# A change to a kernel

A Trainium2 kernel in Tile for eight cores. Each change is traced through the code before it is run; then its result is given, and at the end why.

## The inputs

From the reference program:

~~~python
D_MODEL = 1024
BATCH = 1
SEQ = 512
DEPTH = 1
CHUNK = 64
HEAD_DIM = 64
N_FOX_HEADS = D_MODEL // (2 * HEAD_DIM)
N_SB_HEADS = D_MODEL // (2 * HEAD_DIM)
N_HEADS = N_FOX_HEADS + N_SB_HEADS
D_FOX = N_FOX_HEADS * HEAD_DIM
D_SB = N_SB_HEADS * HEAD_DIM
D_MIX = D_FOX + D_SB
QBLOCK = 128
N_EXPERTS = 16
N_GROUPS = 4
EXPERTS_PER_GROUP = N_EXPERTS // N_GROUPS
TOP_K = 2
D_EXPERT = D_MODEL
EXPERT_BLOCK = 128
DEEPNORM_ALPHA = (2 * DEPTH) ** 0.25
DEEPNORM_BETA = (8 * DEPTH) ** -0.25
LN_EPS = 1e-5
RMS_EPS = 1e-6
N_MOD = 6
SPLIT_POINTS = (D_FOX, 2 * D_FOX, 3 * D_FOX, 4 * D_FOX, 4 * D_FOX + N_FOX_HEADS,
                4 * D_FOX + N_FOX_HEADS + D_SB, 4 * D_FOX + N_FOX_HEADS + 2 * D_SB)
N_IN = 4 * D_FOX + N_FOX_HEADS + 3 * D_SB
kernel_name = "hybrid_fox_stickbreak_grouped_moe_deepnorm"
_drawn_inputs = setup_float32
def setup_float32(seed: int = 0) -> dict:
    key = jax.random.key(0)
    ks = jax.random.split(key, 18)
    f32 = jnp.float32
    nrm = lambda k, shape, s: jax.random.normal(k, shape, f32) * s
    col_scale = jnp.concatenate([jnp.ones((2 * D_FOX,), f32), jnp.full((D_FOX,), DEEPNORM_BETA, f32),
                                 jnp.ones((D_FOX + N_FOX_HEADS + 2 * D_SB,), f32),
                                 jnp.full((D_SB,), DEEPNORM_BETA, f32)])
    return {
        "x": nrm(ks[0], (BATCH, SEQ, D_MODEL), 1.0),
        "c": nrm(ks[1], (BATCH, D_MODEL), 1.0),
        "w_mod": nrm(ks[2], (DEPTH, D_MODEL, N_MOD * D_MODEL), 0.5 * D_MODEL ** -0.5),
        "b_mod": nrm(ks[3], (DEPTH, N_MOD * D_MODEL), 0.02),
        "w_in": nrm(ks[4], (DEPTH, D_MODEL, N_IN), D_MODEL ** -0.5) * col_scale,
        "b_forget": jax.random.uniform(ks[5], (DEPTH, N_FOX_HEADS), f32, 1.0, 5.0),
        "out_norm_g": 1.0 + nrm(ks[6], (DEPTH, D_MIX), 0.02),
        "w_out": nrm(ks[7], (DEPTH, D_MIX, D_MODEL), D_MIX ** -0.5 * DEEPNORM_BETA),
        "ln1_g": 1.0 + nrm(ks[8], (DEPTH, D_MODEL), 0.02),
        "ln1_b": nrm(ks[9], (DEPTH, D_MODEL), 0.02),
        "w_router": nrm(ks[10], (D_MODEL, N_EXPERTS), D_MODEL ** -0.5),
        "b_router": nrm(ks[11], (N_EXPERTS,), 0.01),
        "w_gate": nrm(ks[12], (DEPTH, N_EXPERTS, D_MODEL, D_EXPERT), D_MODEL ** -0.5),
        "w_up": nrm(ks[13], (DEPTH, N_EXPERTS, D_MODEL, D_EXPERT), D_MODEL ** -0.5 * DEEPNORM_BETA),
        "w_down": nrm(ks[14], (DEPTH, N_EXPERTS, D_EXPERT, D_MODEL), D_EXPERT ** -0.5 * DEEPNORM_BETA),
        "ln2_g": 1.0 + nrm(ks[15], (DEPTH, D_MODEL), 0.02),
        "ln2_b": nrm(ks[16], (DEPTH, D_MODEL), 0.02),
    }
def setup_float32(seed=0):
    import zlib
    import numpy as np
    out = dict(_drawn_inputs(seed))
    spreads = {}
    factors = {'out_norm_g': 4.424, 'ln2_g': 2.874, 'ln2_b': 2.858}
    for name, (base, spread) in spreads.items():
        noise = np.random.default_rng([zlib.crc32(name.encode()), seed]).standard_normal(out[name].shape)
        drawn = base * np.exp(spread * noise) if base else spread * noise
        out[name] = __import__('jax').numpy.asarray(drawn.astype(out[name].dtype))
    for name, factor in factors.items():
        out[name] = (out[name] * factor).astype(out[name].dtype)
    return out
def setup_inputs():
    return {k: jnp.asarray(v).astype(jnp.bfloat16) for k, v in setup_float32(0).items()}
~~~

## The kernel

This version passes the check below. Parts that the changes do not touch are left out, as marked.

~~~python
from concourse import mybir
import concourse.bass as bass
from concourse.kernels.custom_comms import mesh
from concourse.dve_ops import TENSOR_MUL_SAT
bf = mybir.dt.bfloat16
f32 = mybir.dt.float32
f16 = mybir.dt.float16
ACT = mybir.ActivationFunctionType
ALU = mybir.AluOpType
AX = mybir.AxisListType
G8 = [list(range(8))]
ALPHA = 2.0 ** 0.25
NEG = -1.0e30
BIG = 3.0e38
i32 = mybir.dt.int32
u32 = mybir.dt.uint32
SYNC = mybir.DependencyInfo(mybir.DependencyClass.Sync, mybir.DependencyReason.DATA)
def input_shard_spec():
    c8 = ("core_a", "core_b", "hbm")
    return {
        "w_gate": (None, None, None, c8),
        "w_up": (None, None, None, c8),
        "w_down": (None, None, c8, None),
    }
def kernel(tc, ins, outs):
# ... lines 26 to 28 left out
    I = {k: ins[k] for k in ins}
    with tc.sbuf_pool(name="sb", bufs=1) as sb:
        early = tc.sbuf_pool(name="early", bufs=1)
        eb = early.__enter__()
        EARLY = {"cT", "wm1", "wm2", "bm1", "bm2", "xs", "wqk", "wv", "bfg", "uT", "qT", "kT", "vv", "gt", "lf", "m1", "m1all", "m2", "m2all", "perm", "pmask",
# ... lines 34 to 37 left out
        def T(shape, dt, name):
            return (eb0 if name in EARLY0 else eb if name in EARLY else sb).tile(shape, dt, name=name)
# ... lines 40 to 69 left out
        late, cost = [], []
        def ld(c, out, in_, eng=q):
            late.append(eng.dma_start(out=out, in_=in_))
            cost.append(c)
# ... lines 74 to 84 left out
        for g in range(4):
            for e in range(4 * g, 4 * g + 4):
                for t, nm in ((wg, "w_gate"), (wu, "w_up")):
                    moe.append((0.79, t[:, e], I[nm][0, e].rearrange("(p k) n -> p k n", k=8)))
            for e in range(4 * g, 4 * g + 4):
                moe.append((0.79, wd[:, e], I["w_down"][0, e]))
        ld(0.03, ong[0:64], I["out_norm_g"][0, ds(pid * 64, 64)].rearrange("(p o) -> p o", o=1))
        ld(0.03, ong[64:128], I["out_norm_g"][0, ds(pid * 64 + 512, 64)].rearrange("(p o) -> p o", o=1))
# ... lines 93 to 113 left out
        for n in range(len(late)):
            r = sum(n >= b for b in runs)
            win_us = 6.4 if r == 0 else 3.3
            lo = 0 if r == 0 else runs[r - 1]
            tot, m = 0.0, n
            while m >= lo and tot + cost[m] <= win_us:
                tot += cost[m]
                m -= 1
            if m < lo:
                gates[r].append(late[n])
            else:
                tc.add_manual_dep(late[n].ins, late[m].ins.name, SYNC, reason="pace")
        first = gates[0]
        def open_gate(lst, ins):
            for d in lst:
                tc.add_manual_dep(d.ins, ins.ins.name, SYNC, reason="pace")
        gp = nc.gpsimd
        onesb = T([128, 128], bf, "onesb")
        nones = T([128, 128], bf, "nones")
# ... lines 133 to 143 left out
        def warm(ps_tile, n, after=None):
            for _ in range(n):
                mm = nc.tensor.matmul(ps_tile[:], wz[:, 0:128], wz[:], start=True, stop=True, skip_group_check=True)
                if after is not None:
                    tc.add_manual_dep(mm.ins, after.ins.name, SYNC, reason="keep the PE clock up")
                    after = None
        gp.affine_select(idb[:], onesb[:], pattern=[[1, 128]], compare_op=ALU.is_equal, fill=0.0, base=0, channel_multiplier=-1)
        nc.vector.tensor_copy(idh[:], idb[:])
# ... lines 152 to 155 left out
        cs = T([128, 8], f16, "cs")
        nc.scalar.activation(sc1[:], cT[:], ACT.Exp, scale=-1.0)
        nc.vector.tensor_scalar(sc1[:], sc1[:], 1.0, None, ALU.add)
        nc.vector.reciprocal(sc1[:], sc1[:])
        nc.vector.tensor_tensor(cs[:], cT[:], sc1[:], ALU.mult)
# ... lines 161 to 171 left out
        FB = T([128, 512], f32, "FB")
# ... lines 173 to 183 left out
        gall = sb.tile([128, 4, 32], f32, name="gall")
        x1all = sb.tile([128, 4, 1024], f16, name="x1all")
        xh = sb.tile([128, 4, 512], bf, name="xh")
        cctx = tc.collective(replica_groups=G8, shared_outs=[m1all[:], m2all[:], a2r[:], x1all[:], gall[:], xh[:]], sems=6)
        cc = cctx.__enter__()
        bcast = cc.remote_dma_broadcast_einops
        with tc.psum_pool(name="ps0", bufs=1) as ps, tc.manual_schedule(engines={mybir.EngineType.PE, mybir.EngineType.Activation}):
            def bank(nm, shape, dt=f32, bufs=1):
                return ps.tile(shape, dt, name=nm, bufs=bufs)
            def xpose(k, px, js):
                for j in js:
                    nc.tensor.transpose(px[:, j * 128:(j + 1) * 128], xs[:, j, k * 128:(k + 1) * 128], idb[:])
            pxs = []
            warm(bank("pl", [128, 512], f32, 2), 5)
            for k in range(5):
                nm = ("z0", "z1", "z2", "pv", "pv")[k]
                pxs.append(bank(nm, [128, 512], bf, 2 if nm == "pv" else 1))
                xpose(k, pxs[k], (0, 1))
            warm(bank("pl", [128, 512], f32, 2), 1)
            p1 = bank("of", [128, 2])
            for j in range(2):
                for k in range(8):
# ... lines 206 to 211 left out
            sca = T([128, 8], f32, "sca")
            nc.vector.tensor_scalar(sca[:], m1all[:, 4:8, :].rearrange("p r j -> p (r j)"), 1.0, None, ALU.add)
            warm(bank("pl", [128, 512], f32, 2), 3)
            for k in range(5):
                xpose(k, pxs[k], (2, 3))
            for k in range(8):
                if k >= 5:
                    pxs.append(bank(("z0", "z1", "z2")[k - 5], [128, 512], bf))
                    xpose(k, pxs[k], range(4))
                if k % 3 == 1:
                    nc.scalar.activation(uT[:, k, :], pxs[k][:], ACT.Identity, bias=m1all[:, k // 2, k % 2:k % 2 + 1], scale=sca[:, k:k + 1])
                else:
                    nc.vector.tensor_scalar(uT[:, k, :], pxs[k][:], sca[:, k:k + 1], m1all[:, k // 2, k % 2:k % 2 + 1], ALU.mult, ALU.add)
            nc.scalar.preload_act_table_set("softplus")
# ... lines 226 to 229 left out
            for k in range(8):
                nc.tensor.matmul(pk[:], wqk[:, k, 128:256], uT[:, k, :], start=(k == 0), stop=(k == 7))
            nc.scalar.activation(qT[:], pq[:], ACT.Copy, scale=0.125)
            kev = nc.vector.tensor_copy(kT[:, 0:256], pk[:, 0:256])
            nc.scalar.activation(kT[:, 256:512], pk[:, 256:512], ACT.Copy)
            with tc.issue_after(kev.ins):
                nc.vector.tensor_scalar(nbf[:], bfg[:], -1.0, None, ALU.mult)
            with tc.issue_after(kev.ins):
                nc.gpsimd.tensor_copy(ongf[:], ong[:])
            pf = bank("of", [128, 512])
            for k in range(8):
                nc.tensor.matmul(pf[:], wv[:, k, 192:193].to_broadcast([128, 128]), uT[:, k, :], start=(k == 0), stop=(k == 7))
            lfb = T([128, 512], f32, "lfb")
            nc.scalar.activation(lfb[:], pf[:], ACT.Softplus, bias=nbf[:], scale=-1.0)
            nc.vector.tensor_tensor_scan(FB[:], lfb[:], wz[:], 0.0, ALU.add, ALU.add)
            pz = []
            for j in range(4):
                L = 512 - j * 128
                z = (bank(f"z{j}", [128, 512]) if j < 3 else bank("pv", [128, 512], f32, 2))[:, 0:L]
                pz.append(z)
                nc.tensor.matmul(z[:, 0:128], idb[:], msb[:], start=True, stop=False, skip_group_check=True)
                nc.tensor.matmul(z, kT[64:128, j * 128:(j + 1) * 128], qT[64:128, j * 128:512], start=False, stop=True, skip_group_check=True)
                nc.scalar.activation(spT[:, j, j * 128:], z, ACT.Softplus)
            nc.scalar.preload_act_table_set("natural_log_exp_and_others")
            def vproj(j):
                pv = bank("pv", [128, 2, 192], f32, 2)
                for i in range(2):
                    for k in range(8):
                        nc.tensor.matmul(pv[:, i, :], uT[:, k, (2 * j + i) * 128:(2 * j + i + 1) * 128], wv[:, k, 0:192], start=(k == 0), stop=(k == 7), skip_group_check=True)
                nc.vector.tensor_copy(vv[:, 2 * j:2 * j + 2, :], pv[:])
            actx = tc.sbuf_pool(name="at", bufs=2)
            at = actx.__enter__()
            def fox_qk(i):
                L = (i + 1) * 128
                pl = bank("pl", [128, 512], f32, 2)
                nc.tensor.matmul(pl[:, i * 128:L], idb[:], mfox[:], start=True, stop=False, skip_group_check=True)
                nc.tensor.matmul(pl[:, 0:L], qT[0:64, i * 128:L], kT[0:64, 0:L], start=False, stop=True, skip_group_check=True)
                nm = at.tile([128, 1], f32, name="nm", bufs=4)
                lg = at.tile([128, 512], f32, name="lg")
                nc.vector.tensor_tensor_reduce(out=lg[:, 0:L], in0=pl[:, 0:L], in1=FB[:, 0:L], scale=-1.0, scalar=BIG, op0=ALU.add, op1=ALU.min, accum_out=nm[:])
                P = at.tile([128, L], f16, name=f"P{i}", bufs=1)
                sl = i
                nc.scalar.activation(P[:, 0:L], lg[:, 0:L], ACT.Exp, bias=nm[:], scale=-1.0, accum_out=smf[:, sl:sl + 1])
                return P
            def fox_t(i, P):
                L = (i + 1) * 128
                pt = bank("pv", [128, 512], f16, 2)
                for j in range(i + 1):
                    nc.tensor.transpose(pt[:, j * 128:(j + 1) * 128], P[:, j * 128:(j + 1) * 128], idh[:])
                PT = at.tile([128, 512], f16, name="PT")
                nc.vector.tensor_copy(PT[:, 0:L], pt[:, 0:L])
                return PT
            def fox_m(i, PT):
                for j in range(i + 1):
                    nc.tensor.matmul(of[:, i, :], PT[:, j * 128:(j + 1) * 128], vv[:, j, 0:64], start=(j == 0), stop=(j == i), skip_group_check=True)
            def sb_acc(j):
                L = 512 - j * 128
                z = pz[j]
                for j2 in range(j, 4):
                    nc.tensor.matmul(z[:, (j2 - j) * 128:L], ntri[:] if j2 == j else nones[:], spT[:, j2, j2 * 128:], start=False, stop=True, skip_group_check=True)
                nc.scalar.activation(wT[:, j, j * 128:], z, ACT.Exp)
            P0 = fox_qk(0)
# ... lines 292 to 299 left out
            sb_acc(0)
            of = bank("of", [128, 4, 64])
            gx = vv[:, :, 128:192]
            nc.scalar.activation(gt[:], gx, ACT.Exp, scale=-1.0)
            nc.scalar.activation(gt[:], gt[:], ACT.Ln, bias=1.0)
            nc.scalar.activation(gt[:], gt[:], ACT.Exp, scale=-1.0)
            T0 = fox_t(0, P0)
            T1 = fox_t(1, P1)
# ... lines 308 to 330 left out
            nc.vector.tensor_reduce(ss8[:, 4:8], sq8[:, 4:8, :], AX.X, ALU.add)
            nc.scalar.activation(sq8[:, 0:4, :], of[:], ACT.Square)
            nc.vector.tensor_reduce(ss8[:, 0:4], sq8[:, 0:4, :], AX.X, ALU.add)
            tadd = nc.vector.tensor_tensor(tt8[:], tt8[:], ss8[:], ALU.add)
            nc.scalar.activation(tt8[:], tt8[:], ACT.Ln, scale=1.0 / 64)
            nc.scalar.activation(rs8[:, :, 0], tt8[:], ACT.Exp, scale=-0.5)
            with tc.issue_after(tadd.ins):
                nc.vector.tensor_tensor(gt[:], of[:], gt[:], ALU.mult)
            nc.vector.tensor_tensor(Oa[:, :, 0:64], gt[:], rs8[:, 0:4, :].to_broadcast([128, 4, 64]), ALU.mult)
            for i in range(4):
                nc.scalar.activation(Oa[:, i, 64:128], os_[:, i, :], ACT.Copy, scale=rs8[:, 4 + i, :])
            for i in range(4):
                nc.tensor.transpose(pot[:, i * 128:(i + 1) * 128], Oa[:, i, :], idh[:])
            warm(wpl, 4)
            open_gate(gates[1], nc.vector.tensor_scalar(a2f, pot[:], ongf[:], None, ALU.mult))
            actx.__exit__(None, None, None)
        early0.__exit__(None, None, None)
        inca = bcast(a2r[:], a2a[:], remote_sem=cc.sems[2], rearrange="R p S f -> S p R f")
        cc.wait_inc(cc.sems[1], incm, acquire=[m2all[:]])
        cc.wait_inc(cc.sems[2], inca, acquire=[a2r[:]])
        lb = sb
        gown = eb.tile([64, 32], f32, name="gown")
        nc.vector.memset(gown[:, 21:32], 0.0)
        eps = eb.tile([128, 1], f32, name="eps")
        eps2 = lb.tile([128, 1], f32, name="eps2")
        nc.vector.memset(eps[:], 1e-5)
        nc.vector.memset(eps2[:], 1e-5 / ALPHA ** 2)
        stri = lb.tile([128, 128], f16, name="stri")
        ones1 = lb.tile([128, 128], f16, name="ones1")
        iot = lb.tile([128, 512], f16, name="iot")
        toki = lb.tile([128, 4], i32, name="toki")
        tokr = lb.tile([128, 4], i32, name="tokr")
        tok = lb.tile([128, 4], f16, name="tok")
        esel = lb.tile([4, 4, 128], f16, name="esel")
        ones4 = lb.tile([4, 4, 128], f16, name="ones4")
        bmf = eb.tile([128, 128], f32, name="bmf")
        idf = eb.tile([128, 128], f32, name="idf")
        onek = lb.tile([128, 128], f16, name="onek")
        zer = lb.tile([128, 16], f32, name="zer")
# ... lines 370 to 373 left out
        gp.affine_select(stri[:], ones1[:], pattern=[[-1, 128]], compare_op=ALU.is_ge, fill=0.0, base=0, channel_multiplier=1)
        nc.vector.tensor_scalar(stri[:], stri[:], -1.0, None, ALU.mult)
        gp.iota(iot[:], pattern=[[1, 512]], base=0, channel_multiplier=0, allow_small_or_imprecise_dtypes=True)
        gp.iota(toki[:], pattern=[[16, 4]], base=0, channel_multiplier=1)
        gp.iota(tokr[:], pattern=[[0, 4]], base=0, channel_multiplier=1)
        nc.vector.tensor_scalar(tokr[:], tokr[:], 4, None, ALU.logical_shift_right)
        nc.vector.tensor_scalar(tokr[:], tokr[:], 48, None, ALU.mult)
        nc.vector.tensor_tensor(tok[:], toki[:], tokr[:], ALU.add)
        gp.affine_select(esel[:], ones4[:], pattern=[[1, 4], [0, 128]], compare_op=ALU.is_equal, fill=0.0, base=0, channel_multiplier=-1)
        nc.vector.tensor_copy(idf[:], idb[:])
        nc.vector.tensor_tensor(bmf[:, 0:64], idf[:, 0:64], idf[:, 64:128], ALU.add)
        nc.vector.tensor_scalar(bmf[:, 0:64], bmf[:, 0:64], 1.0 / 1024, None, ALU.mult)
        nc.vector.tensor_copy(bmf[:, 64:128], bmf[:, 0:64])
        xow = lb.tile([128, 4, 64], f16, name="xow")
        osc = lb.tile([64, 2], f32, name="osc")
        eown = eb.tile([128, 1, 16], f32, name="eown")
        nc.vector.tensor_copy(eown[:, 0, :], idf[:, ds(pid * 16, 16)])
        onef = eb.tile([128, 1], f32, name="onef")
        nc.vector.memset(onef[:], 1.0)
        gfc = lb.tile([128, 8], f32, name="gfc")
        shp = lb.tile([128, 8], f32, name="shp")
        scp = lb.tile([128, 8], f32, name="scp")
        one1 = eb.tile([128, 1], f32, name="one1")
        nc.vector.memset(one1[:], 1.0)
        onep = eb.tile([128, 128], f16, name="onep")
# ... lines 399 to 405 left out
        with tc.psum_pool(name="ps3", bufs=1) as ps, tc.sbuf_pool(name="lt", bufs=1) as lt, tc.manual_schedule(engines={mybir.EngineType.PE}):
            x1 = lt.tile([128, 512], f16, name="x1")
            u2own = lt.tile([128, 8, 64], f16, name="u2own")
            gab = lt.tile([128, 512], f32, name="gab")
            mrs = m2all[:].rearrange("p r j -> p (r j)")
            msp = lt.tile([128, 2, 32], f16, name="msp")
            nc.vector.tensor_copy(msp[:, 0, :], mrs)
            nc.vector.tensor_tensor(msp[:, 1, :], mrs, msp[:, 0, :], ALU.subtract)
            pga = ps.tile([128, 512], f32, name="pga")
            for k in range(8):
                h, j = k // 4, k % 4
                for t in range(2):
                    nc.tensor.matmul(pga[h * 64:h * 64 + 64, j * 128:(j + 1) * 128], msp[:, t, k:k + 1].to_broadcast([128, 64]), idh[:], start=(j == 0 and t == 0), stop=(j == 3 and t == 1), skip_group_check=True)
            nc.scalar.activation(gab[:], pga[:], ACT.Identity, bias=one1[:])
            r1 = lt.tile([128, 512], f32, name="r1")
            py = ps.tile([128, 512], f32, name="py")
# ... lines 422 to 425 left out
            ppm = ps.tile([128, 8, 16], f32, name="ppm")
# ... lines 427 to 429 left out
            pms = lt.tile([128, 2, 8, 8], f32, name="pms")
            for t in range(2):
                nc.vector.tensor_tensor(pms[:, t], ppm[:, :, 8 * t:8 * t + 8], pmask[:].to_broadcast([128, 8, 8]), ALU.mult)
            nc.vector.tensor_reduce(shp[:], pms[:, 0], AX.X, ALU.add)
            nc.vector.tensor_reduce(scp[:], pms[:, 1], AX.X, ALU.add)
            nc.vector.tensor_scalar(scp[:], scp[:], 1.0, None, ALU.add)
            bsp = lt.tile([128, 8], f32, name="bsp")
            nc.vector.tensor_tensor(bsp[:], ln1p[:, 1, :], scp[:], ALU.mult)
            nc.vector.tensor_tensor(shp[:], shp[:], bsp[:], ALU.add)
            nc.vector.tensor_tensor(scp[:], scp[:], ln1p[:, 0, :], ALU.mult)
            shf = lt.tile([128, 8], f32, name="shf")
            l1f = lb.tile([128, 2, 8, 1], f32, name="l1f")
            nc.vector.tensor_copy(l1f[:, :, :, 0], ln1c[:])
            scf = T([128, 8], f32, "scf")
            nc.vector.tensor_scalar(scf[:], mrs[:, 16:24], 1.0, None, ALU.add)
            nc.vector.tensor_tensor(shf[:], l1f[:, 1, :, 0], scf[:], ALU.mult)
            nc.vector.tensor_tensor(shf[:], shf[:], mrs[:, 8:16], ALU.add)
            nc.vector.tensor_tensor(scf[:], scf[:], l1f[:, 0, :, 0], ALU.mult)
            nc.vector.tensor_scalar(gfc[:], mrs[:, 24:32], 1.0, 1.0 / ALPHA, ALU.add, ALU.mult)
            wrs = lt.tile([128, 8, 2, 16], f16, name="wrs")
            wrf = lt.tile([128, 8, 16], f32, name="wrf")
            wrb = lt.tile([128, 8, 16], f32, name="wrb")
# ... lines 452 to 456 left out
            lgt = ps.tile([64, 16], f32, name="plg")
            for k in range(8):
                nc.tensor.matmul(lgt[:], shf[:, k:k + 1].to_broadcast([128, 64]), wrb[:, k, :], start=(k == 0), stop=False)
            pm = lt.tile([64, 5], f32, name="pm")
            nc.vector.memset(pm[:, 0:1], 0.0)
            mxt = lt.tile([64, 8], f32, name="mxt")
            nc.vector.memset(mxt[:], 1.0e38)
            mv = lt.tile([128, 2], f32, name="mv")
            mv2 = lt.tile([128, 2], f32, name="mv2")
            rstd = lt.tile([128, 1], f32, name="rstd")
            nmr = lt.tile([128, 1], f32, name="nmr")
            sqj = lt.tile([128, 512], f32, name="sqj")
# ... lines 469 to 471 left out
            pmv = ps.tile([128, 2], f32, name="pmv")
# ... lines 473 to 476 left out
            nc.scalar.activation(rstd[:], mv2[:, 1:2], ACT.Ln)
            nc.scalar.activation(rstd[:], rstd[:], ACT.Exp, scale=-0.5)
            open_gate(gates[2], nc.vector.tensor_scalar(x1[:], r1[:], mv2[:, 0:1], rstd[:], ALU.subtract, ALU.mult))
            inc = 0
# ... lines 481 to 483 left out
            pxt = ps.tile([128, 2, 4, 64], f16, name="pxt")
# ... lines 485 to 491 left out
            sow = lt.tile([128, 2, 4, 16], f32, name="sow")
            for t, v in enumerate((scp, shp)):
                nc.vector.tensor_tensor(sow[:, t], v[:].rearrange("p (k o) -> p k o", o=1)[:, 4:8].to_broadcast([128, 4, 16]), eown[:].to_broadcast([128, 4, 16]), ALU.mult)
            pso = ps.tile([64, 2], f32, name="pso")
            for t in range(2):
                nc.tensor.matmul(pso[:, t:t + 1], sow[:, t].rearrange("p k a -> p (k a)"), onef[:], start=True, stop=True, skip_group_check=True)
            nc.vector.tensor_copy(osc[:], pso[:])
            warm(py, 11)
            nmx = lt.tile([64, 1], f32, name="nmx")
            pr = lt.tile([64, 16], f32, name="pr")
            sm = lt.tile([64, 1], f32, name="sm")
            nc.vector.tensor_reduce(nmx[:], lgt[:], AX.X, ALU.max, negate=True)
            nc.scalar.activation(pr[:], lgt[:], ACT.Exp, bias=nmx[:], accum_out=sm[:])
            nc.vector.reciprocal(sm[:], sm[:])
            sel = lt.tile([64, 4, 4], f32, name="sel")
            sl = sel[:].rearrange("p a b -> p (a b)")
            nc.vector.scalar_tensor_tensor(sl, pr[:], sm[:], br[:], ALU.mult, ALU.add)
            pp = lt.tile([64, 4, 6], f32, name="pp")
# ... lines 510 to 512 left out
            gs = lt.tile([64, 4], f32, name="gs")
            nc.vector.tensor_reduce(gs[:], pp[:], AX.X, ALU.max)
            gm = lt.tile([64, 1], f32, name="gm")
            nc.vector.tensor_reduce(gm[:], gs[:], AX.X, ALU.max)
            eq = lt.tile([64, 4], f32, name="eq")
            nc.vector.tensor_scalar(eq[:], gs[:], gm[:], -NEG, ALU.is_equal, ALU.mult)
            nc.vector.tensor_tensor_scan(pm[:, 1:5], eq[:], eq[:], 0.0, ALU.max, ALU.max)
            Mb = lt.tile([64, 4, 1], f32, name="Mb")
            nc.vector.tensor_tensor(Mb[:, :, 0], pm[:, 1:5], pm[:, 0:4], ALU.subtract)
            selm = lt.tile([64, 4, 4], f32, name="selm")
            nc.vector.scalar_tensor_tensor(selm[:], Mb[:].to_broadcast([64, 4, 4]), NEG, sel[:], ALU.add, ALU.add)
            nc.vector.tensor_scalar(gown[:, 16:20], Mb[:, :, 0], 0.0, None, ALU.is_gt)
            mx = lt.tile([64, 8], f32, name="mx")
            sf = selm[:].rearrange("p a b -> p (a b)")
            nc.vector.max(mx[:], sf)
            nc.vector.tensor_copy(mxt[:, 0:2], mx[:, 0:2])
            rp = lt.tile([64, 16], f32, name="rp")
# ... lines 530 to 535 left out
            cc.wait_inc(cc.sems[3], inc, acquire=[x1all[:]])
            cc.wait_inc(cc.sems[4], inc2, acquire=[gall[:]])
            nc.vector.tensor_copy(xow[:].rearrange("p j (k a) -> p j k a", a=16), x1all[:, :, ds(pid * 128, 128)].rearrange("p j (a k) -> p j k a", k=8)[:, :, 4:8, :])
        early.__exit__(None, None, None)
        with tc.psum_pool(name="ps4", bufs=1) as ps, tc.sbuf_pool(name="mo", bufs=1) as mo, tc.manual_schedule(engines={mybir.EngineType.PE}):
            PG = [ps.tile([128, 512], f32, name=f"pg{i}") for i in range(2)]
            PU = [ps.tile([128, 512], f32, name=f"pu{i}") for i in range(2)]
            PY = [ps.tile([128, 512], f32, name=f"py{i}") for i in range(2)]
            xsT = mo.tile([128, 8, 1024], bf, name="xsT")
            GB = mo.tile([128, 4, 1024], bf, name="GB")
            CW = (5, 3)
            ych = [mo.tile([128, 1024, CW[h]], bf, name=f"y{h}") for h in range(2)]
            Mh = mo.tile([128, 4, 4], f16, name="Mh")
            evg = nc.vector.tensor_copy(Mh[:], gall[:, :, 16:20].rearrange("p j g -> p g j"))
            pc = ps.tile([128, 2, 16], f32, name="mi")
            nc.tensor.matmul(pc[:, 0, :], ones1[:], Mh[:].rearrange("p g j -> p (g j)"), start=True, stop=True, skip_group_check=True)
            nc.tensor.matmul(pc[:, 1, :], stri[:], Mh[:].rearrange("p g j -> p (g j)"), start=False, stop=True, skip_group_check=True)
            warm(PY[0], 5)
            incl = mo.tile([128, 16], f32, name="incl")
            nc.vector.tensor_tensor_scan(incl[:], pc[:, 0, :], zer[:], 0.0, ALU.add, ALU.add)
            ctl = mo.tile([1, 8], i32, name="ctl")
            pt_ = mo.tile([128, 4, 4], f32, name="pt_")
            nc.vector.tensor_tensor(pt_[:].rearrange("p g j -> p (g j)"), pc[:, 1, :], incl[:], ALU.add)
            nc.vector.tensor_tensor(pt_[:], pt_[:], Mh[:], ALU.mult)
            pos = mo.tile([128, 4], f32, name="pos")
            nc.vector.tensor_reduce(pos[:], pt_[:].rearrange("p g j -> p j g"), AX.X, ALU.add)
            P = mo.tile([128, 4, 512], f16, name="P")
            for j in range(4):
                lastP = nc.vector.tensor_scalar(P[:, j, :], iot[:], pos[:, j:j + 1], None, ALU.is_equal)
            ev = incl[0:1, :].rearrange("p (g j) -> p g j", j=4)[:, :, 3]
            nc.vector.tensor_copy(ctl[:, 4:8], ev)
            cn = mo.tile([1, 4], f32, name="cn")
            nc.vector.tensor_copy(cn[:], ev)
            nc.vector.tensor_tensor(cn[:, 1:4], ev[:, 1:4], ev[:, 0:3], ALU.subtract)
            nc.vector.tensor_scalar(cn[:], cn[:], 1.0, None, ALU.max)
            nc.vector.tensor_copy(ctl[:, 0:4], cn[:])
            pxo = PU[1][0:64, :]
            for j in range(4):
                nc.tensor.matmul(pxo, xow[:, j, :], P[:, j, :], start=(j == 0), stop=(j == 3))
            xos = mo.tile([64, 512], bf, name="xos")
            nc.scalar.activation(xos[:, 256:512], pxo[:, 256:512], ACT.Identity, bias=osc[:, 1:2], scale=osc[:, 0:1])
            xoe = nc.vector.tensor_scalar(xos[:, 0:256], pxo[:, 0:256], osc[:, 0:1], osc[:, 1:2], ALU.mult, ALU.add)
            incx = 0
            for k in range(4):
                incx += bcast(xh[:, k, :], xos[16 * k:16 * k + 16, :], remote_sem=cc.sems[5], repeat="R p f -> S (R p) f")
            cc.wait_inc(cc.sems[5], incx, acquire=[xh[:]])
            with tc.issue_after(xoe.ins):
                gp.memset(xsT[:, :, 512:1024], 0.0)
                gp.memset(GB[:, :, 512:1024], 0.0)
            g4 = mo.tile([128, 4, 4], f16, name="g4")
            g4f = mo.tile([128, 4, 4], f32, name="g4f")
            nc.vector.tensor_reduce(g4f[:], gall[:, :, 0:16].rearrange("p j (g e) -> p j e g", e=4), AX.X, ALU.add)
            rg = mo.tile([128, 4, 1], f32, name="rg")
            nc.vector.reciprocal(rg[:], gall[:, :, 20:21])
            nc.vector.tensor_tensor(g4[:], g4f[:], rg[:].to_broadcast([128, 4, 4]), ALU.mult)
            pgs = ps.tile([4, 512], f32, name="mi")
            for j in range(4):
                nc.tensor.matmul(pgs[:], g4[:, j, :], P[:, j, :], start=(j == 0), stop=(j == 3))
            gsT = mo.tile([4, 512], f16, name="gsT")
            nc.vector.tensor_copy(gsT[:], pgs[:])
            def gate_bcast(e):
                pb = PY[e % 2]
                nc.tensor.matmul(pb[:], esel[:, e, :], gsT[:], start=True, stop=True)
                nc.scalar.activation(GB[:, e, 0:512], pb[:], ACT.Copy)
            for e in range(4):
                gate_bcast(e)
            for k in range(4):
                px = (PG if k % 2 == 0 else PU)[k // 2 % 2]
                for j in range(4):
                    nc.tensor.matmul(px[:], x1all[:, j, :].rearrange("p (a k) -> p k a", k=8)[:, k, :], P[:, j, :], start=(j == 0), stop=(j == 3))
                if k % 2 == 0:
                    nc.vector.tensor_scalar(xsT[:, k, 0:512], px[:], scp[:, k:k + 1], shp[:, k:k + 1], ALU.mult, ALU.add)
                else:
                    lastx = nc.scalar.activation(xsT[:, k, 0:512], px[:], ACT.Identity, bias=shp[:, k:k + 1], scale=scp[:, k:k + 1])
                    if k == 1:
                        open_gate(gates[4], lastx)
            cctx.__exit__(None, None, None)
            with tc.issue_after(lastx.ins):
                nc.scalar.preload_act_table_set("silu_and_others")
            rctx = tc.issue_after(lastP.ins)
            rctx.__enter__()
            nreg = []
            for g in range(4):
                n = nc.tensor.value_load(ctl[0:1, g:g + 1], min_val=1, max_val=512)
                sr = nc.tensor.shape_register(g)
                nc.tensor.move_shape([sr], [[(1, n), (1, 1), (1, 1), (1, 1)]])
                nreg.append(sr)
            sP, sV, sA = [0], [0], [0]
            ain, vin = [], []
            for g in range(4):
                for eng, lst in ((nc.scalar, ain), (nc.vector, vin)):
                    n = eng.value_load(ctl[0:1, g:g + 1], min_val=1, max_val=512)
                    sr = eng.shape_register(g)
                    eng.move_shape([sr], [[(1, n), (1, 1), (1, 1), (1, 1)]])
                    lst.append(sr)
            for g in range(3):
                sP.append(nc.gpsimd.value_load(ctl[0:1, 4 + g:5 + g], min_val=0, max_val=512))
                sV.append(nc.vector.value_load(ctl[0:1, 4 + g:5 + g], min_val=0, max_val=512))
                sA.append(nc.scalar.value_load(ctl[0:1, 4 + g:5 + g], min_val=0, max_val=512))
            rctx.__exit__(None, None, None)
            Pown = mo.tile([128, 4, 64], f16, name="Pown")
            nc.vector.tensor_copy(Pown[:], P[:, :, ds(pid * 64, 64)])
            z = ps.tile([128, 512], f32, name="z")
            zv = [z[:, 0:320].rearrange("p (t c) -> p t c", c=5), z[:, 320:512].rearrange("p (t c) -> p t c", c=3)]
            idxp = mo.tile([128, 4], u32, name="idxp")
            Pp = mo.tile([128, 4, 4, 128], f16, name="Pp")
            last = {}
            def stage(g):
                if g == 0:
                    return [xsT[:, k, 0:512] for k in range(4)] + [xh[:, k, :] for k in range(4)], GB[:, :, 0:512]
                xg = mo.tile([128, 8, 512], bf, name="xg", bufs=2)
                gbt = mo.tile([128, 4, 512], bf, name="gbt", bufs=2)
                if g == 1:
                    nc.vector.tensor_copy(xg[:], xsT[:, :, ds(sV[g], 512)])
                    nc.vector.tensor_copy(gbt[:], GB[:, :, ds(sV[g], 512)])
                else:
                    gp.tensor_copy(xg[:], xsT[:, :, ds(sP[g], 512)])
                    gp.tensor_copy(gbt[:], GB[:, :, ds(sP[g], 512)])
                return [xg[:, k, :] for k in range(8)], gbt[:]
            def gate_up(g, e, src, gb, hT):
                sr = nreg[g]
                pg = PG[e % 2]
                for k in range(8):
                    nc.tensor.matmul(pg[:].shape_from_register(sr), wg[:, 4 * g + e, k, :], src[k].shape_from_register(sr), start=(k == 0), stop=(k == 7))
                pu = PU[e % 2]
                for k in range(8):
                    nc.tensor.matmul(pu[:].shape_from_register(sr), wu[:, 4 * g + e, k, :], src[k].shape_from_register(sr), start=(k == 0), stop=(k == 7))
                si = mo.tile([128, 512], bf, name="si", bufs=3)
                last["silu"] = nc.scalar.activation(si[:].shape_from_register(ain[g]), pg[:].shape_from_register(ain[g]), ACT.Silu)
                nc.vector.custom_op(TENSOR_MUL_SAT, out=si[:].shape_from_register(vin[g]), in0=si[:].shape_from_register(vin[g]), in1=gb[:, e, :].shape_from_register(vin[g]), s0=BIG, s1=-BIG)
                nc.vector.custom_op(TENSOR_MUL_SAT, out=hT[:, e, :].shape_from_register(vin[g]), in0=pu[:].shape_from_register(vin[g]), in1=si[:].shape_from_register(vin[g]), s0=BIG, s1=-BIG)
            def down(g, c, py, hT, on_dve):
                sr = nreg[g]
                for e in range(4):
                    nc.tensor.matmul(py[:].shape_from_register(sr), wd[:, 4 * g + e, c * 128:(c + 1) * 128], hT[:, e, :].shape_from_register(sr), start=(e == 0), stop=(e == 3))
                yo = ych[c // 5]
                if on_dve:
                    ev = nc.vector.tensor_scalar(yo[:, ds(sV[g], 512), c % 5], py[:], gfc[:, c:c + 1], None, ALU.mult)
                else:
                    ev = last["ev"] = nc.scalar.activation(yo[:, ds(sA[g], 512), c % 5], py[:], ACT.Copy, scale=gfc[:, c:c + 1])
                for oc, o in evs:
                    if oc != c:
                        tc.declare_no_dep(ev.ins, o.ins, reason="other columns of the same tile")
                evs.append((c, ev))
            evs = []
            hT = mo.tile([128, 4, 512], bf, name="hT", bufs=2)
            srcg = stage(0)
            nc.vector.tensor_copy(xsT[:, 4:8, 0:512], xh[:])
            nxt = stage(1)
            for e in range(4):
                gate_up(0, e, *srcg, hT)
            for g in range(3):
                srcg = nxt
                if g < 2:
                    nxt = stage(g + 2)
                hn = mo.tile([128, 4, 512], bf, name="hT", bufs=2)
                for e, cs_ in enumerate(((0, 5), (1, 6), (2, 7), (3, 4))):
                    gate_up(g + 1, e, *srcg, hn)
                    for n, c in enumerate(cs_):
                        down(g, c, PY[n], hT, c >= 5)
                hT = hn
                if g == 0:
                    for j in range(4):
                        nc.vector.tensor_copy(Pp[:, j].rearrange("p i (r a) -> p i r a", a=16), P[:, j, :].rearrange("p (r i a) -> p i r a", i=4, a=16))
            rvt = mo.tile([128, 8, 512], bf, name="xg", bufs=2)
            rvf = rvt[:].rearrange("p a f -> p (a f)")
            rv = [rvf[:, 0:2560].rearrange("p (r t) -> p r t", r=8), rvf[:, 2560:4096].rearrange("p (r t) -> p r t", r=8)]
            fat = mo.tile([128, 4, 1024], bf, name="xg", bufs=2)
            ctx2 = tc.collective(replica_groups=G8, shared_outs=[rvt[:], fat[:]], sems=6)
            c2 = ctx2.__enter__()
            for n, c in enumerate((5, 0, 6, 1, 7, 2, 3, 4)):
                down(3, c, (PG + PU + PY)[n % 6], hT, c >= 5 or c == 3)
            with tc.issue_after(last["ev"].ins):
                nc.scalar.preload_act_table_set("natural_log_exp_and_others")
            pzr = ps.tile([128, 8, 64], f32, name="mi")
# ... lines 711 to 713 left out
            zrun = mo.tile([128, 2, 512], f32, name="gbt", bufs=2)
# ... lines 715 to 717 left out
            nc.vector.tensor_tensor(zr, zr, l1f[:, 1].to_broadcast([128, 8, 64]), ALU.add)
            pix = PG[1][:, 0:4]
            for i in range(4):
                for j in range(4):
                    nc.tensor.matmul(pix[:, i:i + 1], Pp[:, j, i, :], tok[:, j:j + 1], start=(i == 0 and j == 0), stop=(j == 3), skip_group_check=True)
            nc.vector.tensor_copy(idxp[:], pix)
            zs = mo.tile([128, 8, 64], f16, name="zs")
            sq = mo.tile([128, 8, 64], f16, name="sq")
            zt, st, se = PY[0], PY[1], PU[0]
            for h in (1, 0):
                c0, c1 = (0, 5) if h == 0 else (5, 8)
                cr = list(range(c0, c1))
                inc = c2.remote_dma_broadcast_einops(rv[h], ych[h][:, 0:512, :].rearrange("p a c -> p (a c)"), remote_sem=c2.sems[h], rearrange="R p (S t) -> S p R t")
                c2.wait_inc(c2.sems[h], inc, acquire=[rv[h]])
                if h:
                    warm(PG[0], 5)
                for R in range(8):
                    nc.tensor.matmul(zv[h].rearrange("p t c -> p (t c)"), idb[:], rv[h][:, R, :], start=(h == 1 and R == 0), stop=(R == 7), skip_group_check=True)
# ... lines 736 to 746 left out
            mn = mo.tile([128, 1], f32, name="mn")
            va = mo.tile([128, 2], f32, name="va")
            rs = mo.tile([128, 1], f32, name="rs")
            fo = mo.tile([128, 512], bf, name="fo")
            nc.vector.tensor_copy(mn[:], st[:, 0:1])
            nc.vector.tensor_scalar(va[:, 0:1], mn[:], mn[:], -1.0, ALU.mult, ALU.mult)
            vop = nc.vector.tensor_tensor(va[:, 1:2], se[:, 0:1], va[:, 0:1], ALU.add)
            nc.scalar.activation(rs[:], va[:, 1:2], ACT.Ln, bias=eps2[:])
            nc.scalar.activation(rs[:], rs[:], ACT.Exp, scale=-0.5)
            with tc.issue_after(vop.ins):
                nc.vector.scalar_tensor_tensor(un, zt[:], mn[:], ln2[:, 0, :], ALU.subtract, ALU.mult)
            nc.vector.scalar_tensor_tensor(fo[:], un, rs[:], ln2[:, 1, :], ALU.mult, ALU.add)
            incs = []
            for j in range(4):
                incs.append(sum(c2.remote_dma_broadcast_einops(fat[:, j, h * 512:(h + 1) * 512], fo[h * 64 + 16 * j:h * 64 + 16 * j + 16, :], remote_sem=c2.sems[2 + j], repeat="R p f -> S (R p) f") for h in range(2)))
            sc = []
            for j in range(4):
                c2.wait_inc(c2.sems[2 + j], incs[j], acquire=[fat[:, j]])
                d = nc.gpsimd.indirect_dma_start(out=outs[0][0], out_offset=bass.IndirectOffsetOnAxis(ap=idxp[:, j:j + 1], axis=0), in_=fat[:, j], in_offset=None)
                for o in sc:
                    tc.declare_no_dep(d.ins, o.ins, reason="the rows of the four scatters are distinct")
                sc.append(d)
            ctx2.__exit__(None, None, None)
~~~

## The check

Each version is built for the chip and then run in the instruction-level simulator with its race detector on. The run must end, and the outputs must be finite and agree with the reference within bounds. A version can fail by a data race, a semaphore race, a deadlock, NaN or inf, wrong values, a read of memory that it has not written, or a refusal by the build. The simulator fills memory that was never written with NaN and refuses most reads of bytes that still belong to an earlier tile. Tile gives a tile its slot at its first write; tiles of one tag take their slots in the order in which the code first writes them, while other ready work may be reordered; a deadlock over slots is found when the kernel is built. The race detector takes semaphore waits and drains, with what follows from them, as order. Queue order serves between TensorE's matmuls and transposes, except in the row-tile case below; on another engine it does not order a compute instruction's write after an earlier compute instruction's read, whatever the distance. It also counts as data races, when nothing orders them, two engines on one PSUM bank and 32-partition quadrant, reads included; two matmuls from different row tiles of one tiling mode into one bank and quadrant; and two Pool instructions in which different Q7 cores both read or both write the same 16 partitions, the cores being counted from each operand's start partition. A wait on an engine's compute instruction covers its earlier compute instructions. Most reads of SBUF or PSUM bytes last written under another tensor's name are refused, padding included.

## Change 1, to the kernel above

~~~diff
--- before.py
+++ after.py
@@ -573,8 +573,9 @@
             for j in range(4):
                 nc.tensor.matmul(pxo, xow[:, j, :], P[:, j, :], start=(j == 0), stop=(j == 3))
             xos = mo.tile([64, 512], bf, name="xos")
-            nc.scalar.activation(xos[:, 256:512], pxo[:, 256:512], ACT.Identity, bias=osc[:, 1:2], scale=osc[:, 0:1])
+            xoa = nc.scalar.activation(xos[:, 256:512], pxo[:, 256:512], ACT.Identity, bias=osc[:, 1:2], scale=osc[:, 0:1])
             xoe = nc.vector.tensor_scalar(xos[:, 0:256], pxo[:, 0:256], osc[:, 0:1], osc[:, 1:2], ALU.mult, ALU.add)
+            tc.declare_no_dep(xoe.ins, xoa.ins, reason="other columns of the same tile")
             incx = 0
             for k in range(4):
                 incx += bcast(xh[:, k, :], xos[16 * k:16 * k + 16, :], remote_sem=cc.sems[5], repeat="R p f -> S (R p) f")
@@ -604,7 +605,7 @@
                 for j in range(4):
                     nc.tensor.matmul(px[:], x1all[:, j, :].rearrange("p (a k) -> p k a", k=8)[:, k, :], P[:, j, :], start=(j == 0), stop=(j == 3))
                 if k % 2 == 0:
-                    nc.vector.tensor_scalar(xsT[:, k, 0:512], px[:], scp[:, k:k + 1], shp[:, k:k + 1], ALU.mult, ALU.add)
+                    lastv = nc.vector.tensor_scalar(xsT[:, k, 0:512], px[:], scp[:, k:k + 1], shp[:, k:k + 1], ALU.mult, ALU.add)
                 else:
                     lastx = nc.scalar.activation(xsT[:, k, 0:512], px[:], ACT.Identity, bias=shp[:, k:k + 1], scale=scp[:, k:k + 1])
                     if k == 1:
@@ -612,27 +613,37 @@
             cctx.__exit__(None, None, None)
             with tc.issue_after(lastx.ins):
                 nc.scalar.preload_act_table_set("silu_and_others")
-            rctx = tc.issue_after(lastP.ins)
-            rctx.__enter__()
-            nreg = []
-            for g in range(4):
-                n = nc.tensor.value_load(ctl[0:1, g:g + 1], min_val=1, max_val=512)
-                sr = nc.tensor.shape_register(g)
-                nc.tensor.move_shape([sr], [[(1, n), (1, 1), (1, 1), (1, 1)]])
-                nreg.append(sr)
-            sP, sV, sA = [0], [0], [0]
-            ain, vin = [], []
-            for g in range(4):
-                for eng, lst in ((nc.scalar, ain), (nc.vector, vin)):
-                    n = eng.value_load(ctl[0:1, g:g + 1], min_val=1, max_val=512)
-                    sr = eng.shape_register(g)
-                    eng.move_shape([sr], [[(1, n), (1, 1), (1, 1), (1, 1)]])
-                    lst.append(sr)
-            for g in range(3):
-                sP.append(nc.gpsimd.value_load(ctl[0:1, 4 + g:5 + g], min_val=0, max_val=512))
-                sV.append(nc.vector.value_load(ctl[0:1, 4 + g:5 + g], min_val=0, max_val=512))
-                sA.append(nc.scalar.value_load(ctl[0:1, 4 + g:5 + g], min_val=0, max_val=512))
-            rctx.__exit__(None, None, None)
+            nreg, ain, vin = [None] * 4, [None] * 4, [None] * 4
+            sP, sV, sA = [0] * 4, [0] * 4, [0] * 4
+            def ld_size(eng, lst, g):
+                n = eng.value_load(ctl[0:1, g:g + 1], min_val=1, max_val=512)
+                lst[g] = eng.shape_register(g)
+                eng.move_shape([lst[g]], [[(1, n), (1, 1), (1, 1), (1, 1)]])
+            def ld_start(eng, lst, g):
+                lst[g] = eng.value_load(ctl[0:1, 3 + g:4 + g], min_val=0, max_val=512)
+            def ld_later(g, e, silu, mul):
+                gg = g + 1 + e // 2 if g == 0 else 3
+                if (g, e) in ((0, 0), (0, 2), (1, 0)):
+                    ld_size(nc.tensor, nreg, gg)
+                    with tc.issue_after(silu.ins):
+                        ld_size(nc.scalar, ain, gg)
+                    with tc.issue_after(mul.ins):
+                        ld_size(nc.vector, vin, gg)
+                elif (g, e) in ((0, 1), (0, 3), (1, 1)):
+                    with tc.issue_after(silu.ins):
+                        ld_start(nc.scalar, sA, gg)
+                    if gg > 1:
+                        with tc.issue_after(mul.ins):
+                            ld_start(nc.vector, sV, gg)
+            ld_size(nc.tensor, nreg, 0)
+            with tc.issue_after(lastx.ins):
+                ld_size(nc.scalar, ain, 0)
+            with tc.issue_after(lastv.ins):
+                ld_size(nc.vector, vin, 0)
+                ld_start(nc.vector, sV, 1)
+            with tc.issue_after(lastv.ins):
+                for g in (2, 3):
+                    ld_start(nc.gpsimd, sP, g)
             Pown = mo.tile([128, 4, 64], f16, name="Pown")
             nc.vector.tensor_copy(Pown[:], P[:, :, ds(pid * 64, 64)])
             z = ps.tile([128, 512], f32, name="z")
@@ -663,7 +674,8 @@
                 si = mo.tile([128, 512], bf, name="si", bufs=3)
                 last["silu"] = nc.scalar.activation(si[:].shape_from_register(ain[g]), pg[:].shape_from_register(ain[g]), ACT.Silu)
                 nc.vector.custom_op(TENSOR_MUL_SAT, out=si[:].shape_from_register(vin[g]), in0=si[:].shape_from_register(vin[g]), in1=gb[:, e, :].shape_from_register(vin[g]), s0=BIG, s1=-BIG)
-                nc.vector.custom_op(TENSOR_MUL_SAT, out=hT[:, e, :].shape_from_register(vin[g]), in0=pu[:].shape_from_register(vin[g]), in1=si[:].shape_from_register(vin[g]), s0=BIG, s1=-BIG)
+                mul = nc.vector.custom_op(TENSOR_MUL_SAT, out=hT[:, e, :].shape_from_register(vin[g]), in0=pu[:].shape_from_register(vin[g]), in1=si[:].shape_from_register(vin[g]), s0=BIG, s1=-BIG)
+                ld_later(g, e, last["silu"], mul)
             def down(g, c, py, hT, on_dve):
                 sr = nreg[g]
                 for e in range(4):
~~~

### Trace

1. Hunks, in the diff's order.
 - First hunk: names the ScalarE evacuation `xoa` and calls `tc.declare_no_dep(xoe.ins, xoa.ins, ...)`. It touches `xos` (SBUF, 64 partitions) and `pxo`, which is `PU[1][0:64, :]` in PSUM.
 - Second hunk: names the VectorE evacuation `lastv` (k = 0, then k = 2).
 - Third hunk: replaces the block of register loads under `issue_after(lastP.ins)` with `ld_size`, `ld_start`, `ld_later` and a few first loads. It touches `ctl[0:1, 0:7]` and the lists `nreg`, `ain`, `vin`, `sP`, `sV`, `sA`.
 - Fourth hunk: names the second multiply `mul` and calls `ld_later` in `gate_up`.

2. First hunk, SBUF side. `xoa` writes `xos[:, 256:512]`; `xoe` writes `xos[:, 0:256]`. In bf16 these are bytes 512 to 1023 and 0 to 511 of each row, so they are disjoint. Both read `osc`, written earlier by `nc.vector.tensor_copy(osc[:], pso[:])`; that is read against read in SBUF. The broadcasts read `xos[16 * k:16 * k + 16, :]`, all 512 columns, and keep their own dependencies on both writers, since only the pair is named. The stated reason holds for `xos`.

3. First hunk, PSUM side. What else do the two instructions share? `xoa` reads `pxo[:, 256:512]` and `xoe` reads `pxo[:, 0:256]`. `PU` tiles are `[128, 512]` f32, that is 2048 bytes per partition, exactly one bank. The column halves are bytes 1024 to 2047 and 0 to 1023 of that same bank. The partitions are 0 to 63, so both instructions touch quadrants 0 and 1. One is on ScalarE, the other on VectorE. The Trainium skill's PSUM page says that any two different engines on one bank and quadrant at once raise a collision, ScalarE read with VectorE read included, disjoint columns included. The check counts the same pair as a race.

4. Is the pair ordered in some other way? Before the change the same-bank dependency between the two engines serialized them; `declare_no_dep` now drops the dependency of this pair. Forward paths:
 - Both wait for the last `pxo` matmul, j = 3, on TensorE. That gives a common start, not an order.
 - `xoe` reads `osc` and `pxo`, none of which ScalarE writes between the two.
 - VectorE work printed just before `xoe` is `lastP`, the `ctl` copies and the `cn` arithmetic, with inputs `incl`, `iot`, `pos`; no printed line there reads a ScalarE result produced after `xoa`.
 - In the other direction, `xoa` reads `osc` and `pxo`; the `osc` write is far earlier than `xoe`.
 So no chain of waits leads from `xoa` to `xoe` or back. With P ready, the matmuls end, both engines are released by the same event, and each reads 256 columns. The reads overlap in time as well as being unordered.

5. Is `down` a comparable use of `declare_no_dep`? There `(0, 5)` goes to `PY[0]` and `PY[1]`, two banks; a later `down` into the same `PY` begins with matmuls that wait for the earlier evacuation. For c = 5 on VectorE from `PY[1]` and c = 4 on ScalarE from `PY[1]`, the order passes through TensorE's write. Those pairs therefore stay apart in each bank. The new pair has no TensorE write between its two reads, so it lacks that protection.

6. Second hunk: `lastv` ends as the k = 2 instruction, `lastx` as k = 3. Names only; both exist before use.

7. Third hunk, indices. Old starts were `ctl[4 + g]` for g = 0..2 stored at list index 1..3; new `ld_start` reads `3 + g` for g = 1..3, the columns 4, 5, 6. Equal. Sizes read column g, equal. `ctl` has one tile with a single name and both halves are written (`ctl[:, 4:8]`, `ctl[:, 0:4]`) before any load.

8. Are registers loaded before use? Group 0: `nreg[0]`, `ain[0]`, `vin[0]` are set before `gate_up(0, 0)`. `stage(1)` needs `sV[1]`, loaded at the start. `stage(2)` and `stage(3)` need `sP[2]`, `sP[3]`, loaded at the start. At (0, 0), gg = 0 + 1 + 0 = 1: sizes for group 1. At (0, 1), gg = 1: `sA[1]`; `gg > 1` is false, and `sV[1]` is already there. At (0, 2), gg = 2: sizes; at (0, 3), gg = 2: `sA[2]`, `sV[2]`. At (1, 0) and (1, 1), gg = 3: sizes, then `sA[3]`, `sV[3]`. First uses: `gate_up(1, ...)` after group 0, `gate_up(2, ...)` after the g = 0 trip, whose last loads came earlier; `gate_up(3, ...)` in trip g = 2 follows the loads made in trip g = 0 when `gate_up(1, ...)` ran. `down(1)` in trip g = 1 finds `sA[1]`; `down(3)` finds `sA[3]` and `sV[3]`. No `None` is reached, and index 0 of the starts stays 0.

9. Could the `issue_after` edges form a cycle? Each load on ScalarE follows a silu of an earlier group, and each on VectorE a multiply of an earlier group; nothing before those needs the loaded value. `stage(1)` waits for `sV[1]` behind `lastv`, which precedes it in data anyway. The Pool loads sit under `issue_after(lastv.ins)`, whose edge covers only instructions on VectorE, so they get none and need only `ctl`. TensorE loads sit in its written order behind group 0 matmuls and wait for `ctl` alone. No cycle appears.

10. Weighing. The register moves hold. The `declare_no_dep` leaves two engines reading one PSUM bank on quadrants 0 and 1 with nothing ordering them, on every schedule. The collision comes before the expert phase, so it is met first. The forecast is a data race at `pxo`, a PSUM bank conflict between `xoa` and `xoe`.

Verdict before the run: it fails with a data race (chance of passing: 6 in 100).

### Result

The version failed with a data race.

~~~text
concourse.bass_interp.WorkerRaceCondition: Worker process crashed during simulation: 1 (exit code 1), 2 (exit code 1), 3 (exit code 1), 4 (exit code 1), 5 (exit code 1), 6 (exit code 1), 7 (exit code 1), 8 (exit code 1)
Worker 1 raised bass_rust.PsumBankConflict: PSUM bank conflict (core 0): DVE READ(pu1_905) and the earlier Activation READ(pu1_905) both use PSUM bank 3, partitions 0-31, and nothing orders them: the earlier instruction is Activation instruction #38 and engine DVE is only synchronized with Activation instructions through #37. Two engines may not access one 2048-byte PSUM bank within the same 32-partition quadrant at the same time, reads included and whether or not their bytes overlap (here partitions 0-63 on Activation and 0-63 on DVE): the bank is one single-ported RAM per partition and the h [cut]
Prior Instruction I-946 : ACT Activation wait:S[PE_88]>=323 out=[dt.bfloat16@xos_945_set+256:[[512, 64], [1, 256]]] in=[dt.float32@pu1_905_set+256:[[512, 64], [1, 256]], dt.float32@osc_658_set+1:[[2, 64], [1, 1]], dt.float32@osc_658_set:[[2, 64], [1, 1]], 0] func=ActivationFunctionType.Identity  update:S[Activation_88]++1 layer=timed_kernel
Current Instruction I-947 : DVE TensorScalarPtr wait:S[PE_88]>=323 out=[dt.bfloat16@xos_945_set:[[512, 64], [1, 256]]] in=[dt.float32@pu1_905_set:[[512, 64], [1, 256]], dt.float32@osc_658_set:[[2, 64], [1, 1]], dt.float32@osc_658_set+1:[[2, 64], [1, 1]]] op0=AluOpType.mult reverse0=False op1=AluOpType.add reverse1=False apply_transpose=False is_tensor_scalar_addr=False is_scalar_tensor_tensor=False is_tensor_tensor_scan=False negate_second_output=False  update:S[DVE_88]++1 layer=timed_kernel
~~~

## Trying a fix

Steps 3 and 4 found it: `pu1_905` is `pxo` in `PU[1]`, bank 3; I-946 is `xoa`, I-947 `xoe`, both waiting only for `S[PE_88]>=323`. DVE knows Activation through #37, not #38. The added `tc.declare_no_dep` line must go, restoring the wait.

~~~diff
--- before.py
+++ after.py
@@ -576,5 +576,4 @@
             xoa = nc.scalar.activation(xos[:, 256:512], pxo[:, 256:512], ACT.Identity, bias=osc[:, 1:2], scale=osc[:, 0:1])
             xoe = nc.vector.tensor_scalar(xos[:, 0:256], pxo[:, 0:256], osc[:, 0:1], osc[:, 1:2], ALU.mult, ALU.add)
-            tc.declare_no_dep(xoe.ins, xoa.ins, reason="other columns of the same tile")
             incx = 0
             for k in range(4):
~~~

Without the declaration Tile again makes `xoe` wait for `xoa` on their shared bank, as in the passing kernel. The register loads stay as changed; their columns of `ctl` and their order before each first use hold in steps 7 to 9. The remaining risk is a second fault in those loads, which the crash came too early to test: a schedule cycle would have stopped the build, so only a late race or wrong register value could still show. Chance of passing: 88 in 100.

The patched version passed the check.

The run confirms that the dropped order was the fault: with the line gone, `xoe` waits for `xoa` again and the check passes. That cures the race, though the patched version was not run on a chip. It gives up the overlap of the two evacuations, which would need separate PSUM banks or quadrants. The register hunks stay and passed together; none was tested alone.

## Why change 1 failed

The deciding rule is in the message and on the Trainium skill's PSUM page: two engines may not use one bank within one 32-partition quadrant at once, reads included, whatever the columns. In the kernel before the change, the dependency that the declaration removes kept the pair in order.

A chip's results would be harmed if the reads overlap: the PSUM page measured ScalarE read against VectorE read raising the error, with colliding readers mostly getting wrong data, and less of it for smaller footprints. This pair on a chip: not run.

The trace in hindsight. The forecast was right. Step 4 decided it: the last `pxo` matmul is "a common start, not an order", which the equal PE waits confirm. Its sentence "The reads overlap in time as well as being unordered" goes too far: the message shows only that nothing orders them, and a common wait does not fix when each engine starts.

Step 8 holds; its indices recount correctly. Step 5 holds too: within a trip `down` uses c = 0 and 5, 1 and 6, 2 and 7, 3 and 4, the first of each pair in `PY[0]` and the second in `PY[1]`.

Step 9 is false in part at "Each load on ScalarE follows a silu of an earlier group, and each on VectorE a multiply of an earlier group": the size loads of group 0 follow `lastx` on ScalarE and `lastv` on VectorE, and the load of `sV[1]` follows `lastv`. Its "TensorE loads sit in its written order behind group 0 matmuls" also misses `ld_size(nc.tensor, nreg, 0)`, which is written before them. Its conclusion, that no cycle appears, stands. The patched version keeps the register hunks, and its pass bears out the conclusions of steps 7 to 9 in the simulator.

To carry over. When a change declares two instructions on different engines independent because they write disjoint columns, check every operand they share: two engines that access one PSUM bank and quadrant, by reads or by writes, still need an order. Otherwise their accesses must lie in different banks or different quadrants.
